# A change to a kernel

A Trainium2 kernel in raw Bass. Each change is traced through the code before it is run; then its result is given, and at the end why.

## The inputs

From the reference program:

~~~python
D_MODEL = 1024
BATCH = 1
SEQ = 256
DEPTH = 2
HEAD_DIM = 64
SWA_Q_HEADS = 8
SWA_KV_HEADS = 2
SWA_G = SWA_Q_HEADS // SWA_KV_HEADS
DSA_Q_HEADS = 8
DSA_KV_HEADS = 1
DSA_G = DSA_Q_HEADS // DSA_KV_HEADS
IDX_HEADS = 8
IDX_DIM = 32
TOPK_MAX = 256
WINDOW = 128
BLOCK = 128
ROPE_THETA = 10000.0
PLE_DIM = 256
MIX_WIDTH = (SWA_Q_HEADS + DSA_Q_HEADS) * HEAD_DIM
D_FF = -(-(8 * D_MODEL) // (3 * 256)) * 256
DN_ALPHA = (2 * DEPTH) ** 0.25
DN_BETA = (8 * DEPTH) ** -0.25
LN_EPS = 1e-5
NEG = -1e30
IN_SIZES = (SWA_Q_HEADS * HEAD_DIM, SWA_KV_HEADS * HEAD_DIM, SWA_KV_HEADS * HEAD_DIM,
            DSA_Q_HEADS * HEAD_DIM, DSA_KV_HEADS * HEAD_DIM, DSA_KV_HEADS * HEAD_DIM,
            IDX_HEADS * IDX_DIM, IDX_DIM, IDX_HEADS)
IN_COLS = sum(IN_SIZES)
MEM_LEN = 256
MLA_HEADS = 8
MLA_NOPE = 64
MLA_ROPE = 32
MLA_V = 64
MLA_Q_RANK = 384
MLA_KV_RANK = 256
ROPE_BASE = 10000.0
NSA_HEADS = 8
NSA_KV_HEADS = 2
NSA_GROUP = NSA_HEADS // NSA_KV_HEADS
NSA_DH = 64
def setup_inputs(seed=0):
    out = dict(first_inputs(seed))
    for name, value in second_inputs(seed + 1).items():
        if name != "x":
            out[name + "_2"] = value
    return out
def setup_inputs(seed=0):
    import zlib
    import numpy as np
    out = dict(_drawn_inputs(seed))
    spreads = {}
    factors = {'attn_sinks': 8.0,
     'idx_k_g': 7.342,
     'idx_k_b': 8.0,
     'ln_in_g_2': 2.711,
     'ln_mem_g_2': 8.0,
     'ln_mem_b_2': 5.586,
     'mla_cq_g_2': 8.0,
     'mla_ckv_g_2': 8.0,
     'nsa_pe_k_2': 8.0,
     'nsa_w1_k_2': 3.11,
     'nsa_b1_k_2': 8.0,
     'nsa_w2_k_2': 3.294,
     'nsa_pe_v_2': 8.0,
     'nsa_b1_v_2': 8.0,
     'ffn_conv_b_2': 6.466}
    for name, (base, spread) in spreads.items():
        noise = np.random.default_rng([zlib.crc32(name.encode()), seed]).standard_normal(out[name].shape)
        drawn = base * np.exp(spread * noise) if base else spread * noise
        out[name] = __import__('jax').numpy.asarray(drawn.astype(out[name].dtype))
    for name, factor in factors.items():
        out[name] = (out[name] * factor).astype(out[name].dtype)
    return out
~~~

## The kernel

This version passes the check below. Parts that the changes do not touch are left out, as marked.

~~~python
from contextlib import ExitStack
import math
import numpy as np
import concourse.bass as bass
from concourse import mybir
F32 = mybir.dt.float32
F32R = mybir.dt.float32r
I32 = mybir.dt.int32
ALU = mybir.AluOpType
ACT = mybir.ActivationFunctionType
AX = mybir.AxisListType
P = 128
S = 256
NT = S // P
D = 1024
KD = D // P
L = 2
# ... lines 18 to 20 left out
H = 8
DH = 64
# ... lines 23 to 36 left out
NC = 15
MD = 96
# ... lines 39 to 43 left out
SWA, DSA, SLC, WIN, MLA = "swa", "dsa", "slc", "win", "mla"
# ... lines 45 to 78 left out
        for g, (c0, c1) in enumerate(groups):
# ... lines 80 to 114 left out
        tiles.append(((2, "w1", l, 0), rows(w["nsa_w1_k_2"][l])))
        tiles.append(((2, "w1", l, 1), rows(w["nsa_w1_v_2"][l])))
# ... lines 117 to 138 left out
def plan_units():
    units = []
# ... lines 141 to 147 stand in the diff
            chunk0.append(m)
# ... lines 149 to 154 stand in the diff
    n_tiles = len(tiles)
    ring = [i for i in range(n_tiles) if i not in extra]
    seq = {i: q for q, i in enumerate(ring)}
    extra_use = {i: e for e, i in enumerate(sorted(extra))}
    halved = [i for i in ring if tiles[i][0][1] != "w1"]
# ... lines 160 to 176 left out
    units, chunk0 = plan_units()
    def memory_slot(block, l, step):
        if step not in slots[block]:
            return None
        return 16 * (block - 1) + 8 * l + slots[block].index(step)
    def unit0(block, l):
        return next(u for u, x in enumerate(units) if x[0] == block and x[1] == l)
    with ExitStack() as ctx:
        def sb(name, shape, dt=F32):
            return ctx.enter_context(nc.sbuf_tensor(name, [P] + shape, dt))
        def sem(name):
            return ctx.enter_context(nc.semaphore(name))
        with nc.sbuf_tensor("raw", [P, NL, 2048], F32) as raw:
# ... lines 190 to 193 left out
        with nc.sbuf_tensor("sy", [P, 2, 2048], F32) as sy:
            pass
        ext = sb("ext", [2, 2048], F32R)
        xhi = sb("xhi", [KD, S], F32R)
        xlo = sb("xlo", [KD, S], F32R)
        gb = sb("gb", [2, D])
        r1 = sb("r1", [4096])
        r2 = sb("r2", [4608])
        with nc.sbuf_tensor("r3r", [P, 4096], F32R) as r3r:
# ... lines 203 to 205 left out
        pt = sb("pt", [4, 512])
        plo = sb("plo", [512], F32R)
        with nc.sbuf_tensor("cblocks", [P, 2560], F32) as cblocks:
            pass
        rr = sb("rr", [2560], F32R)
        ident = sb("ident", [P])
# ... lines 212 to 232 left out
        den = sb("den", [2, H])
        rden = sb("rden", [2, H])
        esink = sb("esink", [2, 2, H])
# ... lines 236 to 244 left out
        vbd = sb("vbd", [2, 4 * DH])
        krope = sb("krope", [NT, 32])
        gates = sb("gates", [NT, 3 * H])
        varc = sb("varc", [4])
        rstdc = sb("rstdc", [4])
# ... lines 250 to 256 stand in the diff
        psa = ctx.enter_context(nc.psum_tensor("psa", [P, 4, 512], F32))
        tile_loaded = [sem(f"tile_loaded{i}") for i in range(NL)]
# ... lines 259 to 278 left out
        act_turned = sem("act_turned")
        act_hi = sem("act_hi")
        act_ready = sem("act_ready")
# ... lines 282 to 295 left out
        relu_done = sem("relu_done")
        icomb_done = sem("icomb_done")
# ... lines 298 to 307 stand in the diff
        stored = sem("stored")
        alibi_loaded = sem("alibi_loaded")
# ... lines 310 to 331 left out
        cmp_scores = sem("cmp_scores")
        cmp_shifted = sem("cmp_shifted")
# ... lines 334 to 341 stand in the diff
        kv_loaded = sem("kv_loaded")
        xq_ready = sem("xq_ready")
# ... lines 344 to 356 left out
        gb2 = r3[:, 0:2 * D].rearrange("p (i d) -> p i d", i=2)
        gbm = r3[:, 2 * D:4 * D].rearrange("p (i d) -> p i d", i=2)
# ... lines 359 to 365 stand in the diff
        ptok = pt[:, 0, :].rearrange("p (t d) -> p t d", t=NT)
        pT_hi = [rr[:, 2048:2560].rearrange("p (k s) -> p k s", k=2), r3r[:, 0:512].rearrange("p (k s) -> p k s", k=2)]
# ... lines 368 to 385 left out
        mtmp = sy[:, 0, 1024:2048].rearrange("p (i c) -> p i c", i=4)
# ... lines 387 to 393 stand in the diff
        xqT = r3[:, 0:2048].rearrange("p (k s) -> p k s", k=KD)
# ... lines 395 to 417 left out
        def turned_bank(t, b):
            return psa[:, 2 * t + b, :].rearrange("p (k s) -> p k s", k=4)
        def bc(ap, n):
            return ap.unsqueeze(1).broadcast_to([P, n, ap.shape[1]])
        def bci(ap, n):
            return ap.unsqueeze(2).broadcast_to([P, ap.shape[1], n])
        norms = {}
        def add_norm(key, g, b, place=gb):
# ... lines 426 to 445 left out
            gb_before[ti[(2, "g", l, 3)]] = (2, "3", l)
# ... lines 447 to 456 stand in the diff
            part_list += [(1, "in", l, g) for g in range(4)]
# ... lines 458 to 498 left out
        block = ctx.enter_context(nc.Block())
        @block.sync
        def _(sp):
            sp.dma_start(ident[:], c["ident"]).then_inc(ident_loaded, 16)
            def load_gb(key):
                x = norms[key]
                if x["place"] is gb2:
                    sp.wait_ge(x_ready, XR * (norms[(1, "1", 1)]["n"] + 1))
                elif x["n"]:
                    sp.wait_ge(x_ready, XR * max(z["n"] + 1 for z in norms.values() if z["place"] is gb and z["n"] < x["n"]))
                sp.dma_start(x["place"][:, 0, :], x["g"].partition_broadcast(P)).then_inc(gb_loaded, 16)
                sp.dma_start(x["place"][:, 1, :], x["b"].partition_broadcast(P)).then_inc(gb_loaded, 16)
            small = [(dst, src, consts_loaded) for dst, src in const_dmas]
            small += [(dst, src, params_loaded) for dst, src in param_dmas]
# ... lines 513 to 519 stand in the diff
                elif key[1] == "xo" and key[3] == 0:
                    l = key[2]
                    mine = kv_halves[16 * l:16 * (l + 1)]
                    sp.dma_start(xkT, mine[0:8].rearrange("n p s -> p n s")).then_inc(kv_loaded, 16)
                    for t in range(NT):
                        sp.dma_start(xvt[:, t, :].rearrange("p (k c) -> p k c", k=4),
                                     mine[8 + t:16:2].rearrange("k p c -> p k c")).then_inc(kv_loaded, 16)
# ... lines 527 to 533 stand in the diff
                    sp.wait_ge(tile_done, raw_room(i))
                if key == (1, "d", 1, FS - 1):
                    sp.wait_ge(hid_ready, FS + 5)
                    sp.dma_start(rt[:], c["alibi"]).then_inc(alibi_loaded, 16)
                if key[1] == "pp":
                    if key[2] >= 1:
                        sp.wait_ge(x_ready, XR * (norms[(1, "1", key[2] - 1)]["n"] + 1))
                    sp.dma_start(ptok, w["p"][key[2], 0].rearrange("(t p) d -> p t d", p=P)).then_inc(p_loaded, 16)
                sp.dma_start(tile_view("raw", i), tiles[i][1]).then_inc(loaded(i)[0], 16)
                if i == 4:
                    for t in range(NT):
                        sp.dma_start(memory[:, t, :], w["mem_2"][0, t * P:(t + 1) * P, :]).then_inc(mem_loaded, 16)
                    for j, vec in enumerate((w["ln_mem_g_2"], w["ln_mem_b_2"])):
                        sp.dma_start(gbm[:, j, :], vec.partition_broadcast(P)).then_inc(mem_loaded, 16)
                if i == 0:
                    for t in range(NT):
                        sp.dma_start(xtok[:, t, :], w["x"][0, t * P:(t + 1) * P, :]).then_inc(x_loaded[t], 16)
                    load_gb((1, "in", 0))
                if i == 1:
                    for dst, src in angle_dmas:
                        sp.dma_start(dst, src).then_inc(angles_loaded, 16)
                if i >= 3:
                    for dst, src, arrived in small[0:8]:
                        sp.dma_start(dst, src).then_inc(arrived, 16)
                    small = small[8:]
            sp.wait_ge(stored, 16 * NT)
            for stored_half in kv_stored:
                sp.wait_ge(stored_half, 16 * 8 * L)
        @block.tensor
        def _(pe):
# ... lines 564 to 570 left out
            def turns_ready(ready, t, k):
# ... lines 572 to 577 stand in the diff
                for q, t in passes(n, head, tail):
# ... lines 579 to 586 left out
                    tok = slice(t * P, (t + 1) * P)
# ... lines 588 to 596 left out
            def latent_products(key, outs, ah, al):
                wh, wl = take(key)
                kt = wh.shape[1]
                for t in range(NT):
                    for k in range(kt):
                        tok = slice(t * P, (t + 1) * P)
# ... lines 603 to 605 left out
            def by_features(key, bank, ah, al, ready=None):
                wh, wl = take(key)
                kt = wh.shape[1]
                for ch in range(TC // P):
                    for k in range(kt):
                        if ready is not None and ch == 0:
                            turns_ready(ready, NT - 1, k)
                        cols = slice(ch * P, (ch + 1) * P)
# ... lines 614 to 625 stand in the diff
                    for kk in range(4):
                        k = 4 * b + kk
                        ins = pe.transpose(turned_bank(t, b)[:, kk, :], src[:, t, k * P:(k + 1) * P], ident[:])
                    ins.then_inc(act_turned, 1)
# ... lines 630 to 636 left out
            def memory_half(n):
# ... lines 638 to 645 left out
                for k in range(KD):
                    if key[3] < 4:
                        ins = product(psa[:, 3, 0:TC], wh[:, k, piece], wl[:, k, piece], memhi[:, k, :],
                                      memlo[:, k, :], k == 0, k == KD - 1)
                    else:
# ... lines 651 to 666 stand in the diff
                            for a in range(2):
                                h = a * 4 + hf * 2 + b
                                ins = pe.matmul(psw[:, 2 * (i % 2) + a, b * S:b * S + nk],
                                                qT(kind, h, t), kT(kind, h, nk), start=True, stop=True)
                        ins.then_inc(scores_done, 1)
# ... lines 672 to 698 stand in the diff
                            if q % 4 == 0 and m >= 2:
                                pe.wait_ge(pt_ready, m - 1)
                            ins = pe.transpose(psa[:, m % 2, (q % 4) * P:(q % 4 + 1) * P],
                                               soft[:, u % 2, h, kb * P:(kb + 1) * P], ident[:])
                            if q % 4 == 3:
                                ins.then_inc(pt_done, 1)
            def ffn(block, l, f0, norm_key, behind_up=lambda: None):
                def down(j, t, half):
# ... lines 707 to 711 left out
                    for kk in range(2):
                        tok = slice(kk * S + t * P, kk * S + (t + 1) * P)
# ... lines 714 to 739 left out
            for l in range(L):
# ... lines 741 to 743 left out
                for t in range(NT):
                    if t and l:
                        norm_turns(x_in, 0)
                    for half in range(2):
                        for kk in range(2):
                            tok = slice(t * P, (t + 1) * P)
# ... lines 750 to 761 left out
                def index_scores(t):
                    nk = (t + 1) * P
# ... lines 764 to 811 left out
                attention(
                    1, l,
                    lambda kind, h, t: headT[64 * (h // 4):64 * (h // 4) + 64, b0[kind] + h % 4, t * P:(t + 1) * P],
# ... lines 815 to 824 stand in the diff
                def next_p():
# ... lines 826 to 831 left out
            for l in range(L):
# ... lines 833 to 853 left out
                for q in range(5):
# ... lines 855 to 860 left out
                    for kk in range(2):
                        for t in range(NT):
                            if q < 2:
                                src = nqp[:, t, (2 * q + kk) * P:(2 * q + kk + 1) * P]
                            elif q == 2:
                                c0 = (KSL, KWN)[kk]
                                src = proj2[:, t, c0:c0 + P]
                            else:
                                src = kdup[:, t, 2 * (q - 3) + kk, :, :].rearrange("p e d -> p (e d)")
# ... lines 870 to 873 left out
                for t in range(NT):
                    for half in range(2):
                        for kk in range(2):
                            tok = slice(t * P, (t + 1) * P)
# ... lines 878 to 891 left out
                for i in range(2):
# ... lines 893 to 895 left out
                    w1 = tile_view("raw", ti[key])
# ... lines 897 to 919 left out
                for t in range(NT):
                    for r in range(4):
                        for a in range(2):
                            ins = pe.matmul(psw[:, a, t * 64 + r * 16:t * 64 + (r + 1) * 16],
# ... lines 924 to 942 stand in the diff
                    2, l,
                    lambda kind, h, t: (mqT[0:MD, h, t * P:(t + 1) * P] if kind == MLA else
                                        nsaT[64 * (h // 4):64 * (h // 4) + 64, h % 4, t * P:(t + 1) * P]),
                    lambda kind, h, nk: (mkT[0:MD, h, 0:nk] if kind == MLA else
# ... lines 947 to 957 stand in the diff
                    by_features((2, "xq", l, k), bank2(psw, k), xhi, xlo, (2, "1", l) if k == 0 else None)
# ... lines 959 to 988 left out
        def _(act):
# ... lines 990 to 995 left out
            def serve(key):
                while nxt[0] < len(split_order) and hi_room(split_order[nxt[0]]) <= ti[key] + 1:
                    split(split_order[nxt[0]])
                    nxt[0] += 1
# ... lines 1000 to 1003 left out
            def turned_hi(key, t, hi=xhi):
                for b in range(2):
                    act.wait_ge(act_turned, 4 * turn[key] + 2 * t + b + 1)
                    nc.scalar.activation(hi[:, 4 * b:4 * b + 4, t * P:(t + 1) * P], turned_bank(t, b),
                                         ACT.Copy).then_inc(act_hi, 1)
# ... lines 1009 to 1037 left out
            def p_high(l, bank):
                act.wait_ge(p_turned, l + 1)
                nc.scalar.activation(pT_hi[l], bank2(psw, bank), ACT.Copy).then_inc(p_hi, 1)
            def memory_store(n, place):
# ... lines 1042 to 1047 left out
                nc.scalar.activation(place, psa[:, 3, 0:TC], ACT.Copy).then_inc(kv_staged, 1)
                act.wait_ge(kv_staged, n + 1)
                act.dma_start(kv_halves[n], place).then_inc(kv_stored[n % 2], 16)
# ... lines 1051 to 1057 stand in the diff
                        nk = (t + 1) * P
                        act.wait_ge(smax_done, i + 1)
                        if kind == SWA:
                            hs = esink[:, u % 2, 1, :].rearrange("p (a q) -> p a q", a=2)[:, :, 2 * hf:2 * hf + 2]
                            nc.scalar.activation(hs, esink[:, u % 2, 0, :].rearrange(
                                "p (a q) -> p a q", a=2)[:, :, 2 * hf:2 * hf + 2], ACT.Exp)
                        for b in range(2):
                            for a in range(2):
                                h = a * 4 + hf * 2 + b
                                ins = nc.scalar.activation(soft[:, u % 2, h, 0:nk], soft[:, u % 2, h, 0:nk], ACT.Exp,
                                                           bias=nmx[:, u % 2, h:h + 1], scale=1.0,
                                                           accum_out=den[:, u % 2, h:h + 1])
                        ins.then_inc(exp_done, 1)
# ... lines 1071 to 1078 stand in the diff
                                owner = max(x for x in range(len(chunk0) - 1) if chunk0[x] <= m - 4)
                                act.wait_ge(pv_done, owner + 1)
                            nc.scalar.activation(pt[:, m % 4, :], psa[:, m % 2, :], ACT.Copy).then_inc(pt_ready, 1)
                    if half is not None and half % 2:
                        serve((2, "kv", half // 16, half // 2 % 8))
# ... lines 1084 to 1088 left out
            for l in range(L):
                x_in = (1, "in", 0) if l == 0 else (1, "2", l - 1)
                for t in range(NT):
                    for half in range(2):
# ... lines 1093 to 1096 left out
                        nc.scalar.activation(ple[:, t, half * 512:(half + 1) * 512], psw[:, 2 * t + half, :],
                                             ACT.Copy).then_inc(pp_ready, 1)
# ... lines 1099 to 1114 left out
                def rectified(t):
                    nk = (t + 1) * P
# ... lines 1117 to 1134 left out
                def proj_out(g, t):
                    c0, c1 = IN1_GROUPS[g]
                    nc.scalar.activation(proj1[:, t, c0:c1], token_bank(g, t)[:, 0:c1 - c0],
                                         ACT.Copy).then_inc(proj_ready, 1)
                evict(1, "in", l, 7, 3, proj_out, {(1, 0): second_tokens},
                      {(3, 1): memory_hi, (4, 1): first_heads_out, (5, 1): lambda: rectified(0)})
                rectified(1)
# ... lines 1142 to 1149 stand in the diff
                                         scale=-1.0).then_inc(pg_exp, 1)
                evict(1, "pg", l, 4, 3, gate_exp_out, {(1, 0): lambda: turned_hi((1, "1", l), 1)})
# ... lines 1152 to 1167 left out
            for l in range(L):
# ... lines 1169 to 1171 left out
                def latent_out():
                    for b in range(3):
                        act.wait_ge(c_turned, 3 * l + b + 1)
                        for kk in range(2 if b < 2 else 1):
                            k = 2 * b + kk
                            row = cqg_row(l) + k if k < 3 else ckvg_row(l) + k - 3
                            ins = nc.scalar.activation(ctmp[:, k, :], psa[:, b, kk * S:(kk + 1) * S], ACT.Copy,
                                                       scale=pcol[:, 0, row:row + 1])
                        ins.then_inc(c_v, 1)
                def proj2_out(g, t):
                    c0, c1 = IN2_GROUPS[g]
# ... lines 1183 to 1208 left out
                for b in range(4):
                    act.wait_ge(mla_turned, 8 * l + b + 1)
                    nc.scalar.activation(mqT[0:MD, 2 * b:2 * b + 2, :], bank2(psa, b)[0:MD], ACT.Copy).then_inc(mla_ready, 1)
                for i in range(2):
                    act.wait_ge(tile_done, ti[(2, "w1", l, i)] + 1)
# ... lines 1214 to 1217 left out
                for b in range(4):
                    act.wait_ge(mla_turned, 8 * l + b + 5)
                    nc.scalar.activation(mkT[0:MD, 2 * b:2 * b + 2, :], bank2(psa, b)[0:MD], ACT.Copy).then_inc(mla_ready, 1)
                act.wait_ge(cmp_shifted, l + 1)
                nc.scalar.activation(pcmp[:, :, :, 0:16].rearrange("p t h n -> p (t h) n"),
                                     scmp.rearrange("p t (h n) -> p (t h) n", h=H), ACT.Exp).then_inc(cmp_exp, 1)
# ... lines 1224 to 1231 stand in the diff
                    nc.scalar.activation(xqT[:, 2 * k:2 * k + 2, :], bank2(psw, k), ACT.Copy).then_inc(xq_ready, 1)
                    serve((2, "xq", l, k))
# ... lines 1234 to 1240 left out
                for h in range(4):
                    act.wait_ge(xp_turned, 4 * l + h + 1)
                    nc.scalar.activation(pt[:, h, :], psa[:, h, :], ACT.Copy).then_inc(xpT_ready, 1)
# ... lines 1244 to 1272 left out
        def _(dve):
# ... lines 1274 to 1279 left out
            def serve(key):
                while nxt[0] < len(split_order) and hi_room(split_order[nxt[0]]) <= ti[key] + 1:
                    split(split_order[nxt[0]])
                    nxt[0] += 1
# ... lines 1284 to 1310 left out
            def turned_lo(key, t, hi=xhi, lo=xlo):
                tok = slice(t * P, (t + 1) * P)
                for b in range(2):
                    dve.wait_ge(act_hi, 4 * turn[key] + 2 * t + b + 1)
                    ks = slice(4 * b, 4 * b + 4)
                    v.tensor_tensor(lo[:, ks, tok], turned_bank(t, b), hi[:, ks, tok].bitcast(F32),
                                    ALU.subtract).then_inc(act_ready, 1)
            def mixed_lo(key):
                for b in range(4):
                    dve.wait_ge(act_hi, 4 * turn[key] + b + 1)
                    ks = slice(2 * b, 2 * b + 2)
                    v.tensor_tensor(xlo[:, ks, :], bank2(psa, b), xhi[:, ks, :].bitcast(F32),
                                    ALU.subtract).then_inc(act_ready, 1)
            def p_low(l, bank):
                dve.wait_ge(p_hi, l + 1)
                v.tensor_tensor(pT_lo[l], bank2(psw, bank), pT_hi[l].bitcast(F32), ALU.subtract).then_inc(p_ready, 1)
            def rope(x, cos, sin, t1, t2, writes):
# ... lines 1328 to 1331 left out
                v.tensor_tensor(t2[:, :, hw:wd], x[:, :, 0:hw], bc(sin[:, hw:wd], nh), ALU.mult)
                dve.drain()
# ... lines 1334 to 1350 stand in the diff
                                v.tensor_tensor_reduce(
                                    out=soft[:, u % 2, h, 0:nk], in0=psw[:, 2 * (i % 2) + a, b * S:b * S + nk],
                                    in1=mask(kind, h, t), scale=scale[kind], scalar=LOWEST, op0=ALU.add, op1=ALU.max,
                                    accum_out=mx[:, u % 2, h:h + 1])
                        dve.drain()
                        def hs(x):
                            return x.rearrange("p (a q) -> p a q", a=2)[:, :, 2 * hf:2 * hf + 2]
                        m, nm = hs(mx[:, u % 2, :]), hs(nmx[:, u % 2, :])
                        if kind == SWA:
                            v.tensor_tensor(m, m, hs(sinkb[:, l, :]), ALU.max)
                            dve.drain()
# ... lines 1362 to 1371 stand in the diff
            def residual_norm(block, name, l, norm_key, by_features, extra_key):
                def join(t, half):
# ... lines 1374 to 1482 left out
            for l in range(L):
# ... lines 1484 to 1494 left out
                def index_sum(t):
                    nk = (t + 1) * P
                    dve.wait_ge(relu_done, NT * l + t + 1)
                    sc = iscore[:, t, 0:nk]
# ... lines 1499 to 1568 left out
                def top(step):
# ... lines 1570 to 1572 left out
                    nk = (t + 1) * P
                    sc = iscore[:, t, 0:nk]
# ... lines 1575 to 1579 left out
                    if part_:
                        v.tensor_scalar(dmask[:, t, 0:nk], sc, TAKEN / 2, MASKED, ALU.is_gt, ALU.mult)
                        dve.drain()
                        v.tensor_tensor(dmask[:, t, 0:nk], dmask[:, t, 0:nk], causal[:, S - nk:S], ALU.add)
                        dve.drain()
# ... lines 1585 to 1604 stand in the diff
                    dve.wait_ge(pg_exp, 4 * l + j + 1)
# ... lines 1606 to 1651 left out
            for l in range(L):
                for k in range(8):
                    serve((2, "in", l, k))
                    if k == 3:
                        dve.wait_ge(proj2_ready, 8 * l + 4)
                        for j, (c0, n) in enumerate(((CQ, QR), (CKV, KVR))):
                            for t in range(NT):
                                src = proj2[:, t, c0:c0 + n]
# ... lines 1660 to 1665 left out
                        for j, (c0, n) in enumerate(((CQ, QR), (CKV, KVR))):
                            for t in range(NT):
                                src = proj2[:, t, c0:c0 + n]
# ... lines 1669 to 1681 left out
                    for b in range(3):
                        dve.wait_ge(c_v, 3 * l + b + 1)
                        ks = slice(2 * b, min(2 * b + 2, 5))
# ... lines 1685 to 1709 left out
                for i in range(2):
                    dve.wait_ge(nsa_ready, 5 * l + 4 + i)
                    dve.drain()
                    for gr in range(2):
                        for jh in range(2):
                            src = cx[:, 2 * i + gr, :].rearrange("p (n r) -> p r n", r=16)[:, 0:16:2, jh:jh + NC]
# ... lines 1716 to 1721 left out
                v.tensor_copy(kvm[:, :, :, P:KVW],
                              krope[:].unsqueeze(2).broadcast_to([P, NT, H, 32])).then_inc(km_roped, 1)
# ... lines 1724 to 1740 left out
                s3 = scmp.rearrange("p t (h n) -> p (t h) n", h=H)
# ... lines 1742 to 1748 stand in the diff
                v.reciprocal(cden[:], cden[:])
                dve.drain()
                g4 = gates[:].rearrange("p t (h b) -> p b t h", b=3)
                cf3 = coef[:].rearrange("p (t h) -> p t h", t=NT)
                v.tensor_tensor(cf3, cden[:].rearrange("p (t h) -> p t h", t=NT), g4[:, 0], ALU.mult)
# ... lines 1754 to 1787 stand in the diff
                for t in range(NT):
# ... lines 1789 to 1793 left out
                for t in range(NT):
# ... lines 1795 to 1797 left out
                    v.tensor_tensor(xsoft[:, t], xsoft[:, t], bci(xden[:, t, :], S), ALU.mult).then_inc(xp_ready, 1)
# ... lines 1799 to 1843 left out
        def _(pool):
# ... lines 1845 to 1856 left out
            for l in range(L):
# ... lines 1858 to 1862 left out
                for h0, h1 in ((0, H), (H, H + 2)):
                    pool.wait_ge(proj_ready, 8 * l + (5 if h0 == 0 else 7))
                    n, hs = h1 - h0, slice(h0, h1)
# ... lines 1866 to 1919 left out
~~~

## The check

Each version is built for the chip and then run in the instruction-level simulator with its race detector on. The run must end, and the outputs must be finite and agree with the reference within bounds. A version can fail by a data race, a semaphore race, a deadlock, NaN or inf, wrong values, a read of memory that it has not written, or a refusal by the build. The simulator fills memory that was never written with NaN and refuses most reads of bytes that still belong to an earlier tile.

## Change 1, to the kernel above

~~~diff
--- before.py
+++ after.py
@@ -141,7 +141,7 @@
     for l in range(L):
         units += [(1, l, kind, t) for kind in (SWA, DSA) for t in range(NT)]
     for l in range(L):
-        units += [(2, l, kind, t) for kind in (SLC, WIN, MLA) for t in range(NT)]
+        units += [(2, l, MLA, t) for t in range(NT)] + [(2, l, kind, t) for t in range(NT) for kind in (SLC, WIN)]
     chunk0, m = [], 0
     for _, _, _, t in units:
         for _ in range(2):
@@ -149,6 +149,10 @@
             m += t + 1
     chunk0.append(m)
     return units, chunk0
+def mix_part(kind, t):
+    return (0 if kind in (SWA, MLA) else 2) + t
+def mix0(block, l):
+    return 4 * (L * (block - 1) + l)
 def build(nc, w, c, out):
     tiles, ti, geo = plan_tiles(w)
     extra = plan_extra(ti)
@@ -250,7 +254,6 @@
         cmx = sb("cmx", [NT * H])
         cden = sb("cden", [NT * H])
         coef = sb("coef", [NT * H])
-        otmp = sb("otmp", [H * DH])
         xmx = sb("xmx", [NT, 4])
         xden = sb("xden", [NT, 4])
         psw = ctx.enter_context(nc.psum_tensor("psw", [P, 4, 512], F32))
@@ -298,10 +301,12 @@
         scores_done = sem("scores_done")
         smax_done = sem("smax_done")
         exp_done = sem("exp_done")
+        mix_hi = sem("mix_hi")
+        mix_ready = sem("mix_ready")
+        prob_ready = sem("prob_ready")
         pt_done = sem("pt_done")
         pt_ready = sem("pt_ready")
         pv_done = sem("pv_done")
-        o_ready = sem("o_ready")
         pg_exp = sem("pg_exp")
         gate_ready = sem("gate_ready")
         hid_ready = sem("hid_ready")
@@ -334,8 +339,7 @@
         cmp_exp = sem("cmp_exp")
         cmp_turned = sem("cmp_turned")
         cmp_pT = sem("cmp_pT")
-        cmp_pv = sem("cmp_pv")
-        cmp_o = sem("cmp_o")
+        cmp_scaled = sem("cmp_scaled")
         kv_part = sem("kv_part")
         kv_staged = sem("kv_staged")
         kv_stored = [sem(f"kv_stored{i}") for i in range(2)]
@@ -359,7 +363,6 @@
         soft = sy[:].rearrange("p b (h k) -> p b h k", h=H)
         proj1 = r1[:, 0:NT * IN1].rearrange("p (t c) -> p t c", t=NT)
         roped = r2[:, 0:NT * 13 * P].rearrange("p (t c) -> p t c", t=NT)
-        omix = r2[:, 0:NT * D].rearrange("p (t c) -> p t c", t=NT)
         headT = r3[:, 0:13 * S].rearrange("p (b s) -> p b s", b=13)
         relu = sy[:, 1, :].rearrange("p (h k) -> p h k", h=H)
         ple = rt[:].rearrange("p (t d) -> p t d", t=NT)
@@ -387,7 +390,7 @@
         pcmp = pt[:, 0, :].rearrange("p (t h n) -> p t h n", t=NT, h=H)
         cx = pt[:, 1:3, :].rearrange("p a b -> p (a b)").rearrange("p (q s) -> p q s", q=4)
         scmp = pt[:, 3, 0:NT * H * 16].rearrange("p (t c) -> p t c", t=NT)
-        pcT = pt[:, 1, :].rearrange("p (j q) -> p j q", j=4)
+        pcT = cblocks[:, 0:512].rearrange("p (j q) -> p j q", j=4)
         cf = [cblocks[:, 1000 * i:1000 * i + 16 * 2 * NC].rearrange("p (j g n) -> p j g n", j=16, g=2) for i in range(2)]
         xkT = r1[:, 0:2048].rearrange("p (k s) -> p k s", k=KD)
         xvt = r1[:, 2048:4096].rearrange("p (t d) -> p t d", t=NT)
@@ -447,10 +450,10 @@
         gb_before[ti[(1, "g", 1, 4)]] = (2, "in", 0)
         turn_keys = [(1, "in", 0), (2, "mem", 0)]
         for l in range(L):
-            turn_keys += [(1, "mix", l), (1, "1", l)] + ([(1, "2", l)] if l + 1 < L else [])
+            turn_keys += [(1, "1", l)] + ([(1, "2", l)] if l + 1 < L else [])
         turn_keys += [(2, "in", 0)]
         for l in range(L):
-            turn_keys += [(2, "mix", l), (2, "1", l), (2, "xa", l), (2, "2", l)] + ([(2, "3", l)] if l + 1 < L else [])
+            turn_keys += [(2, "1", l), (2, "xa", l), (2, "2", l)] + ([(2, "3", l)] if l + 1 < L else [])
         turn = {key: e for e, key in enumerate(turn_keys)}
         part_list = []
         for l in range(L):
@@ -513,7 +516,7 @@
             for i in load_order:
                 key = tiles[i][0]
                 if key[1] == "xq" and key[3] == 0:
-                    sp.wait_ge(o_ready, unit0(2, key[2]) + 6)
+                    sp.wait_ge(pv_done, 2 * (unit0(2, key[2]) + 6))
                     for stored_half in kv_stored:
                         sp.wait_ge(stored_half, 16 * (8 + 4 * (key[2] + 1)))
                     load_gb(gb_before[i])
@@ -527,7 +530,7 @@
                 elif i in gb_before:
                     load_gb(gb_before[i])
                 if key[1] == "pg" and i in extra:
-                    sp.wait_ge(o_ready, unit0(1, key[2]) + 4)
+                    sp.wait_ge(pv_done, 2 * (unit0(1, key[2]) + 4))
                 elif key[1] == "g" and i in extra:
                     sp.wait_ge(xpT_ready, 4 * (key[2] + 1))
                 elif i not in extra and raw_room(i):
@@ -572,6 +575,9 @@
                 if ready[1] == "xa":
                     if k % 2 == 0:
                         pe.wait_ge(act_ready, 4 * turn[ready] + k // 2 + 1)
+                elif ready[1] == "mix":
+                    if k % 4 == 0:
+                        pe.wait_ge(mix_ready, mix0(ready[0], ready[2]) + 2 * (k // 4) + t + 1)
                 elif k % 4 == 0:
                     pe.wait_ge(act_ready, 4 * turn[ready] + 2 * t + k // 4 + 1)
             def token_stage(block, name, l, n, ready, head, tail, free=lambda g, t: None, before={}):
@@ -614,12 +620,6 @@
                         ins = product(bank[:, ch, :], wh[:, k, cols], wl[:, k, cols], ah[:, k, :], al[:, k, :],
                                       k == 0, k == kt - 1)
                 ins.then_inc(tile_done, 1)
-            def turns(src, t):
-                for b in range(2):
-                    for kk in range(4):
-                        k = 4 * b + kk
-                        ins = pe.transpose(turned_bank(t, b)[:, kk, :], src[:, t, k * P:(k + 1) * P], ident[:])
-                    ins.then_inc(act_turned, 1)
             def norm_turns(key, t, src=xtok):
                 for b in range(2):
                     pe.wait_ge(x_ready, XR * norms[key]["n"] + 2 * t + b + 1)
@@ -651,16 +651,14 @@
                         ins = product(psa[:, 3, 0:TC], memhi[:, k, piece], memlo[:, k, piece], wh[:, k, :],
                                       wl[:, k, :], k == 0, k == KD - 1)
                 ins.then_inc(tile_done if half else kv_part, 1)
-            def attention(block, l, qT, kT, v, before_second=lambda: None):
+            def attention(block, l, qT, kT, v, first_values=lambda t: None):
                 first = 2 * unit0(block, l)
                 count = 2 * sum(1 for x in units if x[0] == block and x[1] == l)
-                for i in range(first, first + count + 2):
+                for i in range(first, first + count + 3):
                     if i < first + count:
                         u, hf = divmod(i, 2)
                         kind, t = units[u][2:]
                         nk = (t + 1) * P
-                        if i == first + 1:
-                            before_second()
                         if i >= 2:
                             pe.wait_ge(smax_done, i - 1)
                         for b in range(2):
@@ -672,27 +670,36 @@
                     n = memory_slot(block, l, i - first)
                     if n is not None:
                         memory_half(n)
-                    if i - 2 >= first:
+                    if i - 3 >= first:
+                        n = i - 3
+                        u, hf = divmod(n, 2)
+                        kind, t = units[u][2:]
+                        if hf == 0 and kind != WIN:
+                            if mix_part(kind, t):
+                                pe.wait_ge(mix_ready, mix0(block, l) + mix_part(kind, t))
+                            if kind == SLC:
+                                first_values(t)
+                        pe.wait_ge(pt_ready, chunk0[n + 1])
+                        for a in range(2):
+                            for kb in range(t + 1):
+                                for b in range(2):
+                                    q = (b * 2 + a) * (t + 1) + kb
+                                    h = a * 4 + hf * 2 + b
+                                    m = chunk0[n] + q // 4
+                                    ins = pe.matmul(psa[64 * b:64 * b + DH, 2, (h // 2) * P:(h // 2 + 1) * P],
+                                                    v(kind, h, kb), pt[:, m % 4, (q % 4) * P:(q % 4 + 1) * P],
+                                                    start=kb == 0 and kind not in (SLC, WIN),
+                                                    stop=kb == t and (kind not in (SLC, WIN) or
+                                                                      (kind == WIN and hf == a == 1)))
+                        ins.then_inc(pv_done, 1)
+                    if first <= i - 2 < first + count:
                         n = i - 2
                         u, hf = divmod(n, 2)
                         kind, t = units[u][2:]
-                        pe.wait_ge(pt_ready, chunk0[n + 1])
-                        if hf == 0 and u >= 1:
-                            pe.wait_ge(o_ready, u)
+                        pe.wait_ge(prob_ready, n + 1)
                         blk = [(b, a, kb) for b in range(2) for a in range(2) for kb in range(t + 1)]
-                        for q, (b, a, kb) in enumerate(blk):
-                            h = a * 4 + hf * 2 + b
-                            m = chunk0[n] + q // 4
-                            ins = pe.matmul(psa[:, 2, h * DH:(h + 1) * DH],
-                                            pt[:, m % 4, (q % 4) * P:(q % 4 + 1) * P], v(kind, h, kb),
-                                            start=(kb == 0), stop=(kb == t))
-                        ins.then_inc(pv_done, 1)
-                    if first <= i - 1 < first + count:
-                        n = i - 1
-                        u, hf = divmod(n, 2)
-                        kind, t = units[u][2:]
-                        pe.wait_ge(exp_done, n + 1)
-                        blk = [(b, a, kb) for b in range(2) for a in range(2) for kb in range(t + 1)]
+                        if n == first and block == 2:
+                            pe.wait_ge(cmp_pT, l + 1)
                         for q, (b, a, kb) in enumerate(blk):
                             h = a * 4 + hf * 2 + b
                             m = chunk0[n] + q // 4
@@ -815,10 +822,7 @@
                     lambda kind, h, nk: headT[64 * (h // 4):64 * (h // 4) + 64, b0[kind] + 4, 0:nk],
                     lambda kind, h, kb: (proj1[:, kb, VA + DH * (h // 4):VA + DH * (h // 4) + DH] if kind == SWA
                                          else proj1[:, kb, VB:VB + DH]))
-                pe.wait_ge(o_ready, unit0(1, l) + 4)
                 pe.wait_ge(kv_staged, 8 * (l + 1))
-                for t in range(NT):
-                    turns(omix, t)
                 token_stage(1, "o", l, 4, (1, "mix", l), 0, 3, before={(3, 1): lambda: norm_turns((1, "1", l), 0)})
                 token_stage(1, "pg", l, 4, (1, "1", l), 3, 0, before={(2, 0): lambda: norm_turns((1, "1", l), 1)})
                 pe.wait_ge(pg_exp, 4 * (l + 1))
@@ -924,19 +928,20 @@
                                             nsaT[64 * a:64 * a + 64, r, t * P:(t + 1) * P],
                                             kct[64 * a:64 * a + 64, :], start=True, stop=True)
                 ins.then_inc(cmp_scores, 1)
-                pe.wait_ge(cmp_exp, l + 1)
+                pe.wait_ge(cmp_scaled, l + 1)
                 pe.wait_ge(mla_ready, 8 * (l + 1))
                 for t in range(NT):
                     for gr in range(2):
                         ins = pe.transpose(psa[:, 0, (2 * t + gr) * P:(2 * t + gr + 1) * P],
                                            pcmp[:, t, 4 * gr:4 * gr + 4, :].rearrange("p h n -> p (h n)"), ident[:])
                 ins.then_inc(cmp_turned, 1)
-                pe.wait_ge(cmp_pT, l + 1)
-                for t in range(NT):
+                def cmp_values(t):
+                    pe.wait_ge(cmp_pT, l + 1)
                     for gr in range(2):
-                        ins = pe.matmul(psw[:, 2 + t, gr * S:(gr + 1) * S], pcT[:, 2 * t + gr, :], vbd[:, gr, :],
-                                        start=True, stop=True)
-                ins.then_inc(cmp_pv, 1)
+                        for pair in range(2):
+                            pe.matmul(psa[:, 2, (2 * gr + pair) * P:(2 * gr + pair + 1) * P],
+                                      vbd[:, gr, pair * P:(pair + 1) * P], pcT[:, 2 * t + gr, :],
+                                      start=gr == pair == 0, stop=False)
                 kblock = {SLC: 4, WIN: 5}
                 vcol = {SLC: VSL, WIN: VWN}
                 attention(
@@ -947,11 +952,8 @@
                                          nsaT[64 * (h // 4):64 * (h // 4) + 64, kblock[kind], 0:nk]),
                     lambda kind, h, kb: (kvm[:, kb, h, 0:DH] if kind == MLA else
                                          proj2[:, kb, vcol[kind] + DH * (h // 4):vcol[kind] + DH * (h // 4) + DH]),
-                    lambda: pe.wait_ge(cmp_o, l + 1))
-                pe.wait_ge(o_ready, unit0(2, l) + 6)
+                    cmp_values)
                 pe.wait_ge(kv_staged, 16 + 8 * (l + 1))
-                for t in range(NT):
-                    turns(omix, t)
                 token_stage(2, "out", l, 4, (2, "mix", l), 0, 3, before={(3, 1): lambda: norm_turns((2, "1", l), 0)})
                 norm_turns((2, "1", l), 1)
                 for k in range(4):
@@ -1051,7 +1053,7 @@
             def attention(block, l):
                 first = 2 * unit0(block, l)
                 count = 2 * sum(1 for x in units if x[0] == block and x[1] == l)
-                for i in range(first, first + count + 1):
+                for i in range(first, first + count + 3):
                     if i < first + count:
                         u, hf = divmod(i, 2)
                         kind, t = units[u][2:]
@@ -1071,8 +1073,16 @@
                     half = memory_slot(block, l, i - first)
                     if half is not None:
                         memory_store(half, stage[block - 1][:, half % 2, :])
-                    if i - 1 >= first:
-                        n = i - 1
+                    if i - 3 >= first and i % 2 == 0:
+                        kind, t = units[(i - 3) // 2][2:]
+                        if kind != SLC:
+                            j = mix_part(kind, t)
+                            act.wait_ge(pv_done, i - 2)
+                            nc.scalar.activation(xhi[:, 2 * j - 2 * t:2 * j - 2 * t + 4, t * P:(t + 1) * P],
+                                                 psa[:, 2, :].rearrange("p (k s) -> p k s", k=4),
+                                                 ACT.Copy).then_inc(mix_hi, 1)
+                    if first <= i - 2 < first + count:
+                        n = i - 2
                         for m in range(chunk0[n], chunk0[n + 1]):
                             act.wait_ge(pt_done, m + 1)
                             if m >= 4:
@@ -1142,8 +1152,6 @@
                 for q in range(2, 8):
                     heads_out(q)
                 attention(1, l)
-                for t in range(NT):
-                    turned_hi((1, "mix", l), t)
                 around_norm(1, "o", l, (1, "1", l), False, (1, "pg", l, 0))
                 def gate_exp_out(g, t):
                     nc.scalar.activation(egate[:, 2 * g + t, :], token_bank(g, t), ACT.Exp,
@@ -1224,8 +1232,6 @@
                 act.wait_ge(cmp_turned, l + 1)
                 nc.scalar.activation(pcT, psa[:, 0, :].rearrange("p (j q) -> p j q", j=4), ACT.Copy).then_inc(cmp_pT, 1)
                 attention(2, l)
-                for t in range(NT):
-                    turned_hi((2, "mix", l), t)
                 around_norm(2, "out", l, (2, "1", l), True, (2, "xq", l, 0))
                 for k in range(4):
                     act.wait_ge(tile_done, ti[(2, "xq", l, k)] + 1)
@@ -1334,17 +1340,17 @@
                 for o, sel in writes:
                     ins = v.tensor_tensor(o, sel(t1), sel(t2), ALU.add)
                 return ins
-            def attention(block, l, mask, scale, finish, between=lambda step: None):
+            def attention(block, l, mask, scale, between=lambda step: None):
                 first = 2 * unit0(block, l)
                 count = 2 * sum(1 for x in units if x[0] == block and x[1] == l)
-                for i in range(first, first + count + 2):
+                for i in range(first, first + count + 3):
                     if i < first + count:
                         u, hf = divmod(i, 2)
                         kind, t = units[u][2:]
                         nk = (t + 1) * P
                         dve.wait_ge(scores_done, i + 1)
                         if u >= 2:
-                            dve.wait_ge(pt_done, chunk0[2 * (u - 1)])
+                            dve.wait_ge(pt_done, chunk0[i - 3])
                         for b in range(2):
                             for a in range(2):
                                 h = a * 4 + hf * 2 + b
@@ -1362,10 +1368,34 @@
                             v.tensor_tensor(hs(esink[:, u % 2, 0, :]), hs(sinkb[:, l, :]), m, ALU.subtract)
                         v.tensor_scalar(nm, m, -1.0, None, ALU.mult).then_inc(smax_done, 1)
                         between(i - first)
-                    if i - 2 >= first and (i - 2) % 2 == 1:
-                        u = (i - 2) // 2
-                        dve.wait_ge(pv_done, 2 * u + 2)
-                        finish(u, units[u][2], units[u][3])
+                    if first <= i - 1 < first + count:
+                        u, hf = divmod(i - 1, 2)
+                        kind, t = units[u][2:]
+                        def hs(x):
+                            return x.rearrange("p (a q) -> p a q", a=2)[:, :, 2 * hf:2 * hf + 2]
+                        dve.wait_ge(exp_done, i)
+                        dn, rd = hs(den[:, u % 2, :]), hs(rden[:, u % 2, :])
+                        if kind == SWA:
+                            v.tensor_tensor(dn, dn, hs(esink[:, u % 2, 1, :]), ALU.add)
+                            dve.drain()
+                        v.reciprocal(rd, dn)
+                        dve.drain()
+                        if kind in (SLC, WIN):
+                            gate = gates[:].rearrange("p t (h b) -> p b t h", b=3)
+                            v.tensor_tensor(rd, rd, hs(gate[:, 1 if kind == SLC else 2, t, :]), ALU.mult)
+                            dve.drain()
+                        nk = (t + 1) * P
+                        x = soft[:, u % 2].rearrange("p (a q) k -> p a q k", a=2)[:, :, 2 * hf:2 * hf + 2, 0:nk]
+                        v.tensor_tensor(x, x, rd.unsqueeze(3).broadcast_to([P, 2, 2, nk]),
+                                        ALU.mult).then_inc(prob_ready, 1)
+                    if i - 3 >= first and i % 2 == 0:
+                        kind, t = units[(i - 3) // 2][2:]
+                        if kind != SLC:
+                            j = mix_part(kind, t)
+                            dve.wait_ge(mix_hi, mix0(block, l) + j + 1)
+                            ks, tok = slice(2 * j - 2 * t, 2 * j - 2 * t + 4), slice(t * P, (t + 1) * P)
+                            v.tensor_tensor(xlo[:, ks, tok], psa[:, 2, :].rearrange("p (k s) -> p k s", k=4),
+                                            xhi[:, ks, tok].bitcast(F32), ALU.subtract).then_inc(mix_ready, 1)
                     half = memory_slot(block, l, i - first - 1)
                     if half is not None and half % 2:
                         serve((2, "kv", half // 16, half // 2 % 8))
@@ -1585,20 +1615,8 @@
                 def mask(kind, h, t):
                     nk = (t + 1) * P
                     return band[:, S - nk:S] if kind == SWA else dmask[:, t, 0:nk]
-                def finish(u, kind, t):
-                    if kind == SWA:
-                        v.tensor_tensor(den[:, u % 2, :], den[:, u % 2, :], esink[:, u % 2, 1, :], ALU.add)
-                        dve.drain()
-                    v.reciprocal(rden[:, u % 2, :], den[:, u % 2, :])
-                    dve.drain()
-                    c0 = 0 if kind == SWA else H * DH
-                    v.tensor_tensor(omix[:, t, c0:c0 + H * DH].rearrange("p (h d) -> p h d", h=H),
-                                    psa[:, 2, :].rearrange("p (h d) -> p h d", h=H),
-                                    bci(rden[:, u % 2, :], DH), ALU.mult).then_inc(o_ready, 1)
                 sc = DH ** -0.5
-                attention(1, l, mask, {SWA: sc, DSA: sc}, finish, top)
-                for t in range(NT):
-                    turned_lo((1, "mix", l), t)
+                attention(1, l, mask, {SWA: sc, DSA: sc}, top)
                 residual_norm(1, "o", l, (1, "1", l), False, (1, "pg", l, 0))
                 for j, (q, t) in enumerate(((1, 0), (1, 1), (3, 0), (3, 1))):
                     g = q // 2
@@ -1742,7 +1760,6 @@
                 v.tensor_reduce(cmx[:], s3, AX.X, ALU.max)
                 dve.drain()
                 v.tensor_tensor(s3, s3, bci(cmx[:], 16), ALU.subtract).then_inc(cmp_shifted, 1)
-                serve((2, "w1", l, 1))
                 dve.wait_ge(cmp_exp, l + 1)
                 v.tensor_reduce(cden[:], pcmp[:, :, :, 0:16].rearrange("p t h n -> p (t h) n"), AX.X, ALU.add)
                 dve.drain()
@@ -1754,34 +1771,15 @@
                 dve.drain()
                 v.tensor_tensor(cf3, cf3, bci(valid[:], H), ALU.mult)
                 dve.drain()
-                dve.wait_ge(cmp_pv, l + 1)
-                for t in range(NT):
-                    ins = v.tensor_tensor(omix[:, t, 512:1024].rearrange("p (h d) -> p h d", h=H),
-                                          psw[:, 2 + t, :].rearrange("p (h d) -> p h d", h=H),
-                                          bci(coef[:, t * H:(t + 1) * H], DH), ALU.mult)
-                ins.then_inc(cmp_o, 1)
+                pc = pcmp[:, :, :, 0:16].rearrange("p t h n -> p (t h) n")
+                v.tensor_tensor(pc, pc, bci(coef[:], 16), ALU.mult).then_inc(cmp_scaled, 1)
+                serve((2, "w1", l, 1))
                 if l == 0:
                     dve.wait_ge(alibi_loaded, 16)
                 def mask2(kind, h, t):
                     nk = (t + 1) * P
                     return causal[:, S - nk:S] if kind == MLA else alibi[:, h, S - nk:S]
-                def finish2(u, kind, t):
-                    rd = rden[:, u % 2, :]
-                    v.reciprocal(rd, den[:, u % 2, :])
-                    dve.drain()
-                    ps = psa[:, 2, :].rearrange("p (h d) -> p h d", h=H)
-                    if kind == MLA:
-                        v.tensor_tensor(omix[:, t, 0:512].rearrange("p (h d) -> p h d", h=H), ps, bci(rd, DH),
-                                        ALU.mult).then_inc(o_ready, 1)
-                        return
-                    v.tensor_tensor(rd, rd, g4[:, 1 if kind == SLC else 2, t, :], ALU.mult)
-                    dve.drain()
-                    v.tensor_tensor(otmp[:].rearrange("p (h d) -> p h d", h=H), ps, bci(rd, DH), ALU.mult)
-                    dve.drain()
-                    v.tensor_tensor(omix[:, t, 512:1024], omix[:, t, 512:1024], otmp[:], ALU.add).then_inc(o_ready, 1)
-                attention(2, l, mask2, {SLC: DH ** -0.5, WIN: DH ** -0.5, MLA: MD ** -0.5}, finish2)
-                for t in range(NT):
-                    turned_lo((2, "mix", l), t)
+                attention(2, l, mask2, {SLC: DH ** -0.5, WIN: DH ** -0.5, MLA: MD ** -0.5})
                 residual_norm(2, "out", l, (2, "1", l), True, (2, "xq", l, 0))
                 for k in range(4):
                     serve((2, "xq", l, k))
~~~

### Trace

1. Hunks in order.
- `plan_units`: block 2 becomes MLA0, MLA1, SLC0, WIN0, SLC1, WIN1.
- `mix_part` and `mix0` are new.
- `otmp` and `omix` are removed. Semaphores: `o_ready`, `cmp_pv`, `cmp_o` out; `mix_hi`, `mix_ready`, `prob_ready`, `cmp_scaled` in.
- `pcT` moves from `pt[:, 1]` to `cblocks[:, 0:512]`.
- The "mix" turn keys go, and sync waits move to `pv_done`.
- PE: values now run at lag 3 into transposed `psa` bank 2, transposes at lag 2, and the compressed values are seeded into bank 2.
- ACT: bank 2 is copied to `xhi`, and `pt` copies have lag 2.
- DVE: probabilities are normalised in `soft`, `xlo` is produced, and `pcmp` is scaled by `coef`.

2. Output layout. `out = lhsT.T @ rhs` with `v` [128 keys, 64] and `pt` [128 keys, 128 queries] gives 64 features by 128 tokens. Head h = 4a+2hf+b lands at partitions 64b, columns 128*(h//2). Head 5 (a=1, hf=0, b=1) goes to partition 64, chunk 2. Features 320..383 belong to k=2, upper half, so this matches. The `xhi` slice `2*j - 2*t` gives 0 for SWA/MLA (j=t) and 4 for DSA/WIN (j=2+t). It is right for all four parts.

3. Accumulation bits with `start=kb == 0`. With t=1 the loop is a, kb, b: (0,0,0) clears quadrants 0-1, (0,0,1) clears quadrants 2-3, and (0,1,b) adds. The a=1 start clears bits over the whole bank, but chunk a=0 is finished and its data stay; the Trainium skill (PSUM) says that only bits are cleared. Unlike a (b, kb) split over one quadrant, no open group is hit.

4. SLC/WIN sum. `cmp_values(t)` writes chunks 0..3 over 128 partitions. Only gr=pair=0 has start, so the bank is cleared once, chunks 1..3 overwrite, and the bits become set. SLC and WIN then add with start False, both halves included. SLC1 has part 3 and calls `cmp_values(1)` after its `mix_ready` wait. Stops occur at WIN, hf=a=1, for both b; `last_mm` has no effect in the skill's account.

5. Compressed values. `vbd[:, gr, pair*128:...]` [128, 128] with `pcT[:, 2t+gr]` yields heads 4gr+2pair and the next, at chunk 2gr+pair. Scaling `pcmp` by `coef` per (t,h), [P,16,16], before the transpose equals scaling the product afterwards. `cden` was reduced and drained before the in-place write, and `coef` is drained too. The transpose waits `cmp_scaled`.

6. Does `pcT` hit live bytes? `cblocks` shares bytes with `rr`. `cf[0]` covers 0:480; its PE reads precede the transposes behind `cmp_turned`, which ACT awaits. `pT_hi[0]` starts at 2048. Other views of `rr` are in lines left out. The move is needed: `pt[:, 1]` is rewritten by attention copies while `cmp_values(1)` runs late. The next write of `cf` belongs to the next layer, after those reads.

7. Removed `cmp_o` and early `cmp_pT` waits. Scores go to `psw` banks 0-3. Banks 0 and 1 held compressed scores, read by DVE before `cmp_scaled`, which PE awaited. Banks 2 and 3 no longer receive compressed outputs. Bank 0 of `psa` is read by the `pcT` copy; the first transposes carry `pe.wait_ge(cmp_pT, l + 1)` at n == first.

8. Soft reuse. `pt_done >= chunk0[i-3]` covers halves through i-4. Step i=2u writes hf=0 heads, last used by half 2u-4; i=2u+1 writes hf=1 heads, used by 2u-3. Each matches exactly.

9. Normalisation. At iteration i DVE handles half i-1 and waits `exp_done` i, which is count (i-1)+1. Sum, reciprocal and gate have drains between them. The operand x is [P,2,2,nk], three free dimensions, which fits the three-pattern `tensor_tensor` form with pairs counted apart from partitions. The scale broadcasts over nk. PE waits `prob_ready` n+1.

10. Could the lags deadlock? Take relative i=5. PE does scores 5 (needs `smax_done` 4), then values 2 (half 0 of unit 1, needs part 0 mixed). Part 0 is copied at ACT i=4 after `pv_done` 2, supplied by PE i=4 values 1, before PE's transposes. DVE i=4 subtracts and posts `mix_ready` 1, needing only scores 4, `exp_done` 4 and `mix_hi`. Then PE transposes 3 need `prob_ready` 4, from DVE i=4. No cycle.
First trips: i=first+2 transposes half 0. Last trip: i=first+count+2 is even, and ACT and DVE drain half count-1.

11. `pt` slots. With two chunks per half, m = c+1 replaces c-3, owned by half n-2. ACT at i copies n=i-2, so it needs values i-4, issued at PE i-1. The `owner` line waits for exactly that.

12. Bank 2 reuse. WIN needs no wait, since nothing reads between SLC and WIN. MLA1, SLC0 and SLC1 wait for 1, 2 and 3. The first unit has no wait: in block 2 earlier readers are behind `mla_ready`; in block 1 ACT's reads in `rectified` precede its first exp, and thus the first `pt_ready`.

13. Early writes to `xhi`/`xlo`. The input projection reads precede attention on PE, whose matmuls complete in order, and ACT waits `pv_done`. Could memory operands or staging live there? `memhi` must survive across layers although the old mix overwrote `xhi`, and the old `turned_hi` had no wait for staged stores, so neither fits. The placement of `nsaT`, `mqT` and `kvm` is in lines left out. An overlay of one of them on `xhi` or `xlo` would be fatal; no printed line shows one.

14. Projection waits. `mix0 + 2*(k//4) + t + 1` gives 1, 2, 3, 4 for (k-half, t). At t=0, bank 2 may still be being read for part 3; `norm_turns` uses `psa` while this stage runs, which suggests its banks are in `psw`, though `token_bank` is left out. Score banks are free through the last `pt_ready`, behind `prob_ready` and `smax_done`.

15. Sync waits. `pv_done` 2*(unit0+4) or 2*(unit0+6) matches two increments per unit, and `cmp_values` adds none. It implies the last soft, `r1` and `r3` reads by PE. Turn counts stay aligned, because transposes, `turned_hi` and `turned_lo` for mix all go together.

16. `serve((2, "w1", l, 1))` moves after `cmp_scaled`. PE's transposes need no weight split, so it only delays.

17. Weighing: no printed line yields a fault. The riskiest new accesses are `xhi` written during attention, ordered by `act.wait_ge(pv_done, i - 2)`, and `pcT` in `cblocks`, ordered by the `cmp_turned` wait. Unseen aliases are the remaining doubt. The forecast is a pass.

Verdict before the run: it passes the check (chance of passing: 77 in 100).

### Result

The version passed the check.

## Why change 1 passed

A near version deadlocked:

~~~text
DeadlockException: Deadlock detected!
simulate(): machine quiescent with 41 timeline(s) still parked — deadlock:
  core 0 I-11448: parked on SemWait { wait: SyncWait { sync_type: semaphore, id: 126, ant_name: Some("act_turned"), wait_mode: sem_ge_imm, wait_value: Some(13), wait_reg: None }, receive_overhead_ns: 8 }
  core 0 I-13600: parked on SemWait { wait: SyncWait { sync_type: semaphore, id: 127, ant_name: Some("act_hi"), wait_mode: sem_ge_imm, wait_value: Some(13), wait_reg: None }, receive_overhead_ns: 7 }
[cut]
~~~

From that version to this one (the hunks that bear on the fault; 2 others are left out):

~~~diff
--- before.py
+++ after.py
@@ -152,4 +152,6 @@
 def mix_part(kind, t):
     return (0 if kind in (SWA, MLA) else 2) + t
+def mix0(block, l):
+    return 4 * (L * (block - 1) + l)
 def build(nc, w, c, out):
     tiles, ti, geo = plan_tiles(w)
@@ -300,4 +302,6 @@
         smax_done = sem("smax_done")
         exp_done = sem("exp_done")
+        mix_hi = sem("mix_hi")
+        mix_ready = sem("mix_ready")
         prob_ready = sem("prob_ready")
         pt_done = sem("pt_done")
@@ -447,8 +451,8 @@
         turn_keys = [(1, "in", 0), (2, "mem", 0)]
         for l in range(L):
-            turn_keys += [(1, "mix", l), (1, "1", l)] + ([(1, "2", l)] if l + 1 < L else [])
+            turn_keys += [(1, "1", l)] + ([(1, "2", l)] if l + 1 < L else [])
         turn_keys += [(2, "in", 0)]
         for l in range(L):
-            turn_keys += [(2, "mix", l), (2, "1", l), (2, "xa", l), (2, "2", l)] + ([(2, "3", l)] if l + 1 < L else [])
+            turn_keys += [(2, "1", l), (2, "xa", l), (2, "2", l)] + ([(2, "3", l)] if l + 1 < L else [])
         turn = {key: e for e, key in enumerate(turn_keys)}
         part_list = []
@@ -574,5 +578,5 @@
                 elif ready[1] == "mix":
                     if k % 4 == 0:
-                        pe.wait_ge(act_ready, 4 * turn[ready] + 2 * (k // 4) + t + 1)
+                        pe.wait_ge(mix_ready, mix0(ready[0], ready[2]) + 2 * (k // 4) + t + 1)
                 elif k % 4 == 0:
                     pe.wait_ge(act_ready, 4 * turn[ready] + 2 * t + k // 4 + 1)
@@ -673,5 +677,5 @@
                         if hf == 0 and kind != WIN:
                             if mix_part(kind, t):
-                                pe.wait_ge(act_ready, 4 * turn[(block, "mix", l)] + mix_part(kind, t))
+                                pe.wait_ge(mix_ready, mix0(block, l) + mix_part(kind, t))
                             if kind == SLC:
                                 first_values(t)
@@ -1075,5 +1081,5 @@
                             nc.scalar.activation(xhi[:, 2 * j - 2 * t:2 * j - 2 * t + 4, t * P:(t + 1) * P],
                                                  psa[:, 2, :].rearrange("p (k s) -> p k s", k=4),
-                                                 ACT.Copy).then_inc(act_hi, 1)
+                                                 ACT.Copy).then_inc(mix_hi, 1)
                     if first <= i - 2 < first + count:
                         n = i - 2
@@ -1387,8 +1393,8 @@
                         if kind != SLC:
                             j = mix_part(kind, t)
-                            dve.wait_ge(act_hi, 4 * turn[(block, "mix", l)] + j + 1)
+                            dve.wait_ge(mix_hi, mix0(block, l) + j + 1)
                             ks, tok = slice(2 * j - 2 * t, 2 * j - 2 * t + 4), slice(t * P, (t + 1) * P)
                             v.tensor_tensor(xlo[:, ks, tok], psa[:, 2, :].rearrange("p (k s) -> p k s", k=4),
-                                            xhi[:, ks, tok].bitcast(F32), ALU.subtract).then_inc(act_ready, 1)
+                                            xhi[:, ks, tok].bitcast(F32), ALU.subtract).then_inc(mix_ready, 1)
                     half = memory_slot(block, l, i - first - 1)
                     if half is not None and half % 2:
~~~

The change moves the mix results off the shared turn counters. It deletes the `turns(omix, t)` calls, the only `act_turned` increments for the mix, so every later `act_turned` wait of the form `4 * turn[key] + ...` can be met only if the mix also leaves `turn_keys`. The line that does this is `turn_keys += [(1, "1", l)] + ...`, with its block 2 twin.

The near version kept `(1, "mix", 0)` at turn 2, so `(1, "1", 0)` was turn 3. `turned_hi` asked for `act_turned` at 4*3+1 = 13. PE had supplied 8 from turns 0 and 1, and at most 4 more could come from the norm turns: 12. ACT parks there. The mix copies still raised `act_hi`, bringing it to 12, so `turned_lo` parks on `act_hi` at 13, waiting for ACT. Both values match the message; naming these two call sites is likely, since it prints only semaphores and values.

Now `(1, "1", 0)` is turn 2 and its first wait is 9. The mix counts alone on `mix_hi` and `mix_ready`, from `mix0`: 0, 4, 8, 12. The rule, that a wait value counts the increments really issued before it, comes from the code and the message.

The changed start and stop flags do not bear on this deadlock.

The trace in hindsight. The forecast was right. Step 15 decided it: "Turn counts stay aligned", together with the key removal listed in step 1; it computed no wait value (9 now, 13 before).

Step 10 is false in "needing only scores 4, `exp_done` 4 and `mix_hi`": at relative i=4, u is past the first two units, so DVE also waits `pt_done` for `chunk0[i - 3]`. PE posted that at relative i=2, so no cycle follows.

Steps 6 and 13 rested on left-out placements, step 12 on the unseen body of `rectified`, and step 14 on the unseen `token_bank`. The pass settles these for the simulator; on a chip they are not run.

To carry over. When a producer is taken off a semaphore whose wait values come from a shared numbering list, recompute the first later wait against the increments still issued, on every semaphore that uses that list.
